# A change to a kernel

A Trainium2 kernel in Tile for eight cores. Each change is traced through the code before it is run; then its result is given, and at the end why.

## The inputs

From the reference program:

~~~python
D_MODEL = 2048
BATCH = 1
SEQ = 256
DEPTH = 1
D_MIX = D_MODEL
CONV_W = D_MIX // 2
CONV_GROUPS = 16
GLA_HEADS = 4
GLA_DV = D_MIX - CONV_W
HEAD_V = GLA_DV // GLA_HEADS
GLA_DK = GLA_DV // 2
HEAD_K = GLA_DK // GLA_HEADS
GATE_RANK = 16
GATE_TAU = 16
CHUNK = 64
CONV_K = 3
D_FF = 5632
EPS = 1e-6
D_IN = 3 * CONV_W + 2 * GLA_DK + 2 * GLA_DV + GATE_RANK
kernel_name = "hybrid_conv_gla_convffn_adaln"
_drawn_inputs = setup_float32
def setup_float32(seed: int = 0) -> dict:
    key = jax.random.key(0)
    ks = jax.random.split(key, 20)
    n = jax.random.normal
    f = jnp.float32
    L = DEPTH
    return {
        "x": n(ks[0], (BATCH, SEQ, D_MODEL), f),
        "c": n(ks[1], (BATCH, D_MODEL), f),
        "w_mod": n(ks[2], (L, D_MODEL, 6 * D_MODEL), f) * (0.5 * D_MODEL ** -0.5),
        "b_mod": 0.01 * n(ks[3], (L, 6 * D_MODEL), f),
        "mix_pre_w": 1.0 + 0.05 * n(ks[4], (L, D_MODEL), f),
        "mix_post_w": 1.0 + 0.05 * n(ks[5], (L, D_MODEL), f),
        "w_in": n(ks[6], (L, D_MODEL, D_IN), f) * D_MODEL ** -0.5,
        "conv_w": n(ks[7], (L, CONV_K, CONV_W), f) * CONV_K ** -0.5,
        "gate_w2": n(ks[8], (L, GATE_RANK, GLA_DK), f) * GATE_RANK ** -0.5,
        "gate_b": 0.01 * n(ks[9], (L, GLA_DK), f),
        "gla_norm_w": 1.0 + 0.05 * n(ks[10], (L, HEAD_V), f),
        "w_out": n(ks[11], (L, D_MIX, D_MODEL), f) * D_MIX ** -0.5,
        "ffn_pre_w": 1.0 + 0.05 * n(ks[12], (L, D_MODEL), f),
        "ffn_post_w": 1.0 + 0.05 * n(ks[13], (L, D_MODEL), f),
        "w_up": n(ks[14], (L, D_MODEL, 2 * D_FF), f) * D_MODEL ** -0.5,
        "ffn_conv_w": n(ks[15], (L, CONV_K, 2 * D_FF), f) * CONV_K ** -0.5,
        "w_down": n(ks[16], (L, D_FF, D_MODEL), f) * D_FF ** -0.5,
    }
def setup_float32(seed=0):
    import zlib
    import numpy as np
    out = dict(_drawn_inputs(seed))
    spreads = {}
    factors = {'b_mod': 3.431,
     'mix_post_w': 3.486,
     'gate_b': 8.0,
     'gla_norm_w': 7.809,
     'ffn_pre_w': 2.985,
     'ffn_post_w': 3.92}
    for name, (base, spread) in spreads.items():
        noise = np.random.default_rng([zlib.crc32(name.encode()), seed]).standard_normal(out[name].shape)
        drawn = base * np.exp(spread * noise) if base else spread * noise
        out[name] = __import__('jax').numpy.asarray(drawn.astype(out[name].dtype))
    for name, factor in factors.items():
        out[name] = (out[name] * factor).astype(out[name].dtype)
    return out
def setup_inputs():
    return {k: jnp.asarray(v).astype(jnp.bfloat16) for k, v in setup_float32(0).items()}
~~~

## The kernel

This version passes the check below. Parts that the changes do not touch are left out, as marked.

~~~python
import numpy as np
import ml_dtypes
import concourse.bass as bass
import concourse.tile as tile
from concourse import mybir
BF = mybir.dt.bfloat16
F32 = mybir.dt.float32
ALU = mybir.AluOpType
ACTF = mybir.ActivationFunctionType
EPS = 1e-6
D = 2048
DFF = 5632
GROUPS = [list(range(8))]
QK_SCALE = 128.0 ** -0.5
def input_shard_spec():
    return {
        "w_out": (None, ("core_a", "core_b", "hbm"), None),
        "w_down": (None, ("core_a", "core_b", "hbm"), None),
    }
def _level_masks():
    j = np.arange(128)[:, None]
    i = np.arange(128)[None, :]
    m = np.zeros((128, 8, 128), np.float32)
    for l in range(7):
        b = 1 << l
        m[:, l + 1, :] = (i // (2 * b) == j // (2 * b)) & ((i // b) % 2 == 1) & ((j // b) % 2 == 0)
    m[:, 0, :] = i == j
    return (m * QK_SCALE).astype(ml_dtypes.bfloat16)
def kernel(tc, ins, outs):
    nc = tc.nc
    out = outs[0]
    V, S, P, G = nc.vector, nc.scalar, nc.tensor, nc.gpsimd
    ET = mybir.EngineType
    ident_d = nc.inline_tensor(np.eye(128, dtype=ml_dtypes.bfloat16), "ident")
    masks_d = nc.inline_tensor(_level_masks(), "lvmasks")
    sel = np.zeros((128, 240), np.float32)
    sel[np.arange(128), 112 + np.arange(128) % 16] = 1.0
    sel_d = nc.inline_tensor(sel.astype(ml_dtypes.bfloat16), "selsum")
    blk = (np.arange(128)[:, None] % 16 == np.arange(128)[None, :] % 16).astype(np.float32)
    blk_d = nc.inline_tensor(blk, "blkones")
    flag = np.zeros((8, 128, 1), np.int32)
    flag[4:] = 1
    flag_d = nc.inline_tensor(flag, "glaflag")
    from contextlib import ExitStack
    with ExitStack() as es:
        wp = es.enter_context(tc.tile_pool(name="wp", bufs=1))
        t8 = es.enter_context(tc.tile_pool(name="t8", bufs=3))
        cp = es.enter_context(tc.tile_pool(name="cp", bufs=1))
        mp = es.enter_context(tc.tile_pool(name="mp", bufs=2))
        rp = es.enter_context(tc.tile_pool(name="rp", bufs=1))
        ps = es.enter_context(tc.tile_pool(name="ps", bufs=4, space=bass.MemoryType.PSUM))
        mA_rx = rp.tile([128, 8, 4], F32, name="mA_rx")
        wa_rx = rp.tile([128, 8, 32], BF, name="wa_rx")
        mB_rx = rp.tile([128, 8, 2], F32, name="mB_rx")
        mS_rx = rp.tile([128, 8, 2], F32, name="mS_rx")
        mH_rx = rp.tile([128, 8, 2], F32, name="mH_rx")
        mC_rx = rp.tile([128, 8, 2], F32, name="mC_rx")
        y_rx = [rp.tile([128, 8, 256], BF, name=f"y_rx{i}") for i in range(2)]
        h_rx = rp.tile([128, 16, 256], BF, name="h_rx")
        f_rx = [t[:].rearrange("p a b -> p (a b)") for t in y_rx]
        hh_rx = [h_rx[:, 8 * i:8 * i + 8, :] for i in range(2)]
        shared = [mA_rx[:], wa_rx[:], mB_rx[:], mS_rx[:], mH_rx[:], mC_rx[:], h_rx[:]] + [t[:] for t in y_rx]
        cc = es.enter_context(tc.collective(replica_groups=GROUPS, shared_outs=shared, sems=20))
        sems = iter(cc.sems)
        es.enter_context(tc.manual_schedule(engines={ET.PE, ET.Activation, ET.SP, ET.DVE, ET.Pool}))
        def send(dst, src, **kw):
            sm = next(sems)
            inc = cc.remote_dma_broadcast_einops(dst, src, remote_sem=sm, **kw)
            cc.wait_inc(sm, inc, acquire=[dst])
        def allgather(dst, src):
            send(dst, src, repeat="R p f -> S p R f")
        chain = []
        depth = [4]
        SYNC = mybir.DependencyInfo(mybir.DependencyClass.Sync, mybir.DependencyReason.DATA)
        todo = []
        held = []
        def load(dst, src):
            todo.append((dst, src))
        def hold(inst):
            held.append(inst)
        def issue(n=1000):
            for dst, src in todo[:n]:
                i = nc.sync.dma_start(out=dst, in_=src)
                if len(chain) >= depth[0]:
                    tc.add_manual_dep(i.ins, chain[-depth[0]].ins.name, SYNC, reason="pace")
                while held:
                    tc.add_manual_dep(i.ins, held.pop().ins.name, SYNC, reason="send first")
                chain.append(i)
            del todo[:n]
        def small(dst, src):
            return nc.sync.dma_start(out=dst, in_=src)
        epsc = cp.tile([128, 1], F32, name="epsc")
        G.memset(epsc[:], EPS)
        def rsqrt(dst, src, scale=1.0):
            S.activation(dst, src, ACTF.Ln, bias=epsc[0:dst.shape[0], :], scale=scale)
            return S.activation(dst, dst, ACTF.Exp, scale=-0.5)
        def bank(tag="b", bufs=4):
            return ps.tile([128, 512], F32, tag=tag, name=tag, bufs=bufs)
        def joint():
            S.preload_act_table_set("natural_log_exp_and_others")
        def silu_set():
            S.preload_act_table(ACTF.Silu)
        ident = cp.tile([128, 128], BF, name="ident")
        identf = cp.tile([128, 128], F32, name="identf")
        masks = cp.tile([128, 8, 128], BF, name="masks")
        selt = cp.tile([128, 240], BF, name="selt")
        blkt = cp.tile([128, 128], F32, name="blkt")
        isgla = cp.tile([128, 1], mybir.dt.int32, name="isgla")
        crow = cp.tile([128, 16], BF, name="crow")
        cact = cp.tile([128, 16], BF, name="cact")
        browA = cp.tile([1, 512], BF, name="browA")
        browB = cp.tile([1, 4, 256], BF, name="browB")
        one1 = cp.tile([1, 1], BF, name="one1")
        onesD = cp.tile([128, 128], BF, name="onesD")
        onesH = cp.tile([128, 128], BF, name="onesH")
        vr1 = cp.tile([16, 128], BF, name="vr1")
        vrows = cp.tile([56, 128], BF, name="vrows")
        frows = cp.tile([40, 128], BF, name="frows")
        vecs = cp.tile([128, 96], F32, name="vecs")
        prew = cp.tile([128, 16], F32, name="prew")
        gw = cp.tile([32, 128], BF, name="gw")
        xown = cp.tile([32, 2048], BF, name="xown")
        alr = cp.tile([32, 256], BF, name="alr")
        act = cp.tile([128, 6, 256], BF, name="act")
        wA = wp.tile([128, 16, 512], BF, tag="mAC", name="wA")
        wB = wp.tile([128, 16, 768], BF, tag="mBwd", name="wB")
        win = wp.tile([128, 12544], BF, tag="winwg", name="win")
# ... lines 128 to 133 left out
        wout = wp.tile([128, 2, 2048], BF, name="wout")
        x_sb = t8.tile([128, 2, 2048], BF, tag="t8", name="x_sb")
        S_sb = cp.tile([128, 8, 2, 128], BF, name="S_sb")
        V.memset(S_sb[:, 0:2, :, :], 0.0)
        wsrc = S_sb[:, 0:2, :, :].rearrange("p a b c -> p (a b c)")
        def warm(n):
            bd = ps.tile([128, 512], F32, tag="tr", name="warm", bufs=2)
            for _ in range(n):
                P.matmul(bd[:], wsrc[:, 0:128], wsrc, start=True, stop=True)
# ... lines 143 to 147 left out
        S.dma_start(out=crow[:], in_=ins["c"][0].rearrange("(p k) -> p k", k=16))
        S.dma_start(out=ident[:], in_=ident_d[:, :])
        pid = nc.sync.partition_id()
# ... lines 151 to 156 left out
        mod = ins["w_mod"][0].rearrange("(p k) n -> p k n", k=16)
        bmod = ins["b_mod"]
# ... lines 159 to 179 left out
        S.dma_start(out=vr1[:], in_=rows("mix_pre_w"))
# ... lines 181 to 185 left out
        issue(2)
        def gsmall(dst, src):
            G.dma_start(out=dst, in_=src)
        def smalls():
# ... lines 190 to 204 left out
        def smalls2():
            for h in range(2):
                gsmall(xown[16 * h:16 * h + 16, :], ins["x"][0][bass.ds(gp * 16 + 128 * h, 16), :])
            for g in range(2):
                gsmall(frows[15 * g:15 * g + 15, :],
                       fcw[:, bass.ds(gp * 704 + g * DFF, 640)].rearrange("k (t p) -> k t p", p=128))
                gsmall(frows[30:33, 64 * g:64 * g + 64], fcw[:, bass.ds(gp * 704 + g * DFF + 640, 64)])
        xn = t8.tile([128, 2, 2048], BF, tag="t8", name="xn")
        sq = t8.tile([128, 2, 2048], BF, tag="t8", name="sq")
        ssx = cp.tile([128, 2], F32, name="ssx")
        rsx = cp.tile([128, 2], F32, name="rsx")
        ssp = cp.tile([128, 2, 2], F32, name="ssp")
        XC = 1152
        ca = cp.tile([128, 16], F32, name="ca")
        cb = cp.tile([128, 16], F32, name="cb")
        def silu_c():
            S.activation(ca[:], crow[:], ACTF.Abs)
            S.activation(ca[:], ca[:], ACTF.Exp, scale=-1.0)
            S.activation(ca[:], ca[:], ACTF.Ln, bias=1.0)
            V.scalar_tensor_tensor(cb[:], crow[:], 0.0, ca[:], ALU.min, ALU.subtract)
            S.activation(cb[:], cb[:], ACTF.Exp)
            V.tensor_tensor(cact[:], cb[:], crow[:], ALU.mult)
# ... lines 227 to 235 left out
        xnT = t8.tile([128, 16, 256], BF, tag="t8", name="xnT")
        def mod_cols(w, c0, brow, ncol, krange, acc):
            for k in krange:
                if k == 0:
                    for j in range(ncol):
                        P.matmul(acc[:, j:j + 1], brow(j), one1[:], start=(j == 0), stop=False, skip_group_check=True)
                for j in range(ncol):
                    P.matmul(acc[:, j:j + 1], w[:, k, c0 + j * 128:c0 + (j + 1) * 128], cact[:, k:k + 1],
                             start=False, stop=(k == 15), skip_group_check=True)
        def mod_res(acc, ncol, nm):
            res = cp.tile([128, ncol], F32, name=nm)
            i = (S.copy if nm in ("mB", "mS", "mH") else V.tensor_copy)(res[:], acc[:, 0:ncol])
            return res, i
        warm(20)
        bv1 = ps.tile([128, 16], BF, tag="s", name="trv1", bufs=2)
# ... lines 251 to 254 left out
        for h in range(2):
            for q in range(4):
                b = ps.tile([128, 4, 128], BF, tag=("tr", "s")[q // 2], name="tr", bufs=2)
# ... lines 258 to 274 left out
        def late_vectors(rows_, c0, n):
            bv = ps.tile([128, 96], BF, tag="tr", name="trv", bufs=2)
            P.transpose(bv[:, 0:n], rows_[:], ident[0:n, 0:n])
            V.tensor_copy(vecs[:, c0:c0 + n], bv[:, 0:n])
        xT = cp.tile([128, 2, 2, 8, 16], F32, name="xT")
        def own_x():
            bx = bank()
            for j in range(2):
                for c in range(8):
                    t, pos = 2 * c + j, 8 * j + c
                    P.matmul(bx[:, pos * 32:(pos + 1) * 32], xown[:, t * 128:(t + 1) * 128], ident[0:32, 0:32],
                             start=True, stop=True)
            return lambda: S.copy(xT[:].rearrange("p h a b c -> p (a b) h c"),
                                  bx[:].rearrange("p (q h c) -> p q h c", h=2, c=16))
        warm(5)
        preA = cp.tile([128, 16], F32, name="preA")
# ... lines 291 to 293 left out
        hT = t8.tile([128, 16, 256], BF, tag="t8", name="hT")
        for t in range(16):
            if t % 3 == 2:
                S.activation(hT[:, t, :], xnT[:, t, :], ACTF.Identity, bias=shm[:, t:t + 1], scale=preA[:, t:t + 1])
            else:
                V.tensor_scalar(hT[:, t, :], xnT[:, t, :], preA[:, t:t + 1], shm[:, t:t + 1], ALU.mult, ALU.add)
        def proj(dst, w, c0, m):
            for k in range(16):
                P.matmul(dst, w[:, k, c0:c0 + m], hT[:, k, :], start=(k == 0), stop=(k == 15))
                yield
        def run(g, n=1000):
            for _ in range(n):
                if next(g, 0) == 0:
                    return
        def seq(*gs):
            for g in gs:
                for _ in g:
                    yield 1
# ... lines 312 to 315 left out
        def alr_mm(k):
            for h in range(2):
                P.matmul(ba[:, h * 16:(h + 1) * 16], hT[:, k, h * 128:(h + 1) * 128], wa[:, k, :],
                         start=(k == 0 and h == 0), stop=(k == 15), skip_group_check=True)
# ... lines 320 to 322 left out
        alt = cp.tile([128, 32], BF, name="alt")
        V.tensor_copy(alt[:], ba[:, 0:32])
        bat = ps.tile([16, 256], BF, tag="tr", name="bat", bufs=2)
# ... lines 326 to 331 left out
        z = t8.tile([128, 256], F32, tag="m2", name="z", bufs=6)
        zn = t8.tile([128, 256], F32, tag="m2", name="zn", bufs=6)
        ga = cp.tile([128, 256], F32, name="ga")
        qk = cp.tile([128, 2, 256], BF, name="qk")
# ... lines 336 to 341 left out
        kq = cp.tile([128, 256], BF, name="kq")
# ... lines 343 to 347 left out
        def projh(b, w, h, k0):
            for k in range(k0, k0 + 8):
                for t in range(2):
                    P.matmul(b[:, t * 128:(t + 1) * 128], w[:, k, t * 128:(t + 1) * 128],
                             hT[:, k, h * 128:(h + 1) * 128], start=(k == 0 and t == 0), stop=(k == 15),
                             skip_group_check=True)
                    yield 1
        pv = [[projh(b1[h], w1, h, k0) for k0 in (0, 8)] for h in range(2)]
        pr = [[projh(b2[h], w2, h, k0) for k0 in (0, 8)] for h in range(2)]
        qp = cp.tile([128, 256], BF, name="qp")
        vc = cp.tile([128, 2, 256], BF, name="vc")
        vt = cp.tile([128, 2, 256], BF, name="vt")
        Ts = [ga]
        V.tensor_tensor(qp[:], qk[:, 0, :], ga[:], ALU.mult)
        T0 = cp.tile([128, 128], F32, name="T0")
# ... lines 363 to 365 left out
        lev = [ps.tile([128, 2, 2, 128], F32, tag="s", name=f"lev{i}", bufs=2) for i in range(4)]
        def smm(l, lhs, rhs):
            for h in range(2):
                P.matmul(lev[l // 2][:, l % 2, h, :], lhs[:, h * 128:(h + 1) * 128],
                         rhs[:, h * 128:(h + 1) * 128], start=True, stop=True)
        def half(h):
            return slice(h * 128, h * 128 + 128)
        def pair_view(b):
            return b[:, 0:256].rearrange("p (t s) -> p t s", t=2)
        def v_tok(h):
            bt = ps.tile([128, 2, 128], BF, tag="tr", name="trvt", bufs=2)
            for t in range(2):
                P.transpose(bt[:, t, :], vc[:, t, half(h)], ident[:])
            S.copy(vt[:, h, :], bt[:].rearrange("p a b -> p (a b)"))
        drip = seq(pv[0][0], pv[0][1], pr[0][0], pr[0][1], pv[1][0], pv[1][1], pr[1][0], pr[1][1])
        sr = cp.tile([128, 2, 256], BF, name="sr")
        u = t8.tile([128, 2, 256], F32, tag="m2", name="u", bufs=6)
        cv = t8.tile([128, 2, 256], F32, tag="m2", name="cv", bufs=6)
        bos = []
        osq = cp.tile([128, 512], BF, name="osq")
        bss = [None, None]
        rso = cp.tile([128, 256], F32, name="rso")
        og = cp.tile([128, 2, 256], BF, name="og")
        yg = cp.tile([128, 2, 256], BF, name="yg")
        y = cp.tile([128, 2, 256], BF, name="y")
        ysend = [t8.tile([128, 8, 16, 16], BF, tag="ys", name=f"ys{i}", bufs=2) for i in range(2)]
        S128 = cp.tile([128, 128], BF, name="S128")
        def conv_in(h):
            hs = half(h)
            V.tensor_tensor(u[:, :, hs], vc[:, :, hs], pair_view(b2[h]), ALU.mult)
        def conv_mix(h):
            lo, hs = h * 128, half(h)
            for t, E in ((1, G), (0, V)):
                E.tensor_scalar(cv[:, t, hs], u[:, t, hs], vecs[:, 54 + t:55 + t], None, ALU.mult)
            for t in range(2):
                for sft, kk in ((1, 1), (2, 0)):
                    a = max(lo, sft)
                    V.scalar_tensor_tensor(cv[:, t, a:lo + 128], u[:, t, a - sft:lo + 128 - sft],
                                           vecs[:, 50 + 2 * kk + t:51 + 2 * kk + t], cv[:, t, a:lo + 128],
                                           ALU.mult, ALU.add)
        def conv_out(h):
            hs = half(h)
            G.tensor_tensor(y[:, :, hs], qk[:, :, hs], cv[:, :, hs], ALU.mult)
# ... lines 409 to 411 left out
        for l in range(7):
# ... lines 413 to 424 left out
            B = 1 << l
# ... lines 426 to 431 left out
            if 0 < l < 6:
                T2 = cp.tile([128, nb], F32, name=f"T{l}")
# ... lines 434 to 439 left out
        def gate_mix(h):
            for d in range(2):
                V.scalar_tensor_tensor(og[:, d, half(h)], bos[h][:, d * 128:(d + 1) * 128],
                                       vecs[:, 48 + d:49 + d], sr[:, d, half(h)], ALU.mult, ALU.mult)
        def gla_mix(h):
            hs = half(h)
            V.tensor_tensor(yg[:, :, hs], og[:, :, hs], rso[:, hs].unsqueeze(1).to_broadcast([128, 2, 128]), ALU.mult)
            V.copy_predicated(y[:, :, hs], isgla[:].unsqueeze(2).to_broadcast([128, 2, 128]), yg[:, :, hs])
        def attend(h, ds=(0, 1)):
            for d in ds:
                o_ = bos[h][:, d * 128:(d + 1) * 128]
                for l in range(8):
                    P.matmul(o_, vt[:, h, d * 128:(d + 1) * 128], S_sb[:, l, h, :], start=(l == 0),
                             stop=(l == 7 and h == 0))
                if h == 1:
                    P.matmul(o_, vt[:, 0, d * 128:(d + 1) * 128], S128[:], start=False, stop=True)
            if 1 in ds:
                S.activation(osq[:, h * 256:(h + 1) * 256], bos[h][:, 0:256], ACTF.Square)
        def norm(h):
            norm_mm(h)
            norm_rs(h)
        def norm_mm(h):
            bss[h] = ps.tile([128, 512], F32, tag="tr", name="bss", bufs=2)
            for d in range(2):
                P.matmul(bss[h][:, 0:128], onesH[:], osq[:, h * 256 + d * 128:h * 256 + (d + 1) * 128],
                         start=(d == 0), stop=(d == 1))
        def norm_rs(h):
            rsqrt(rso[:, half(h)], bss[h][:, 0:128])
        def w_out(h, qs, on_act):
            for q in qs:
                b = ps.tile([128, 512], F32, tag="tr", name="wob", bufs=2) if q % 2 else bank()
                for a in range(4):
                    pos = 4 * q + a
                    dt_ = 2 * (pos % 8) + pos // 8
                    for f in range(2):
                        P.matmul(b[:, a * 128:(a + 1) * 128], wout[:, f, dt_ * 128:(dt_ + 1) * 128], y[:, f, half(h)],
                                 start=(f == 0), stop=(f == 1))
                dst = ysend[h][:, :, 4 * q:4 * q + 4, :].rearrange("p r a t -> p a r t")
                src = b[:].rearrange("p (a r t) -> p a r t", a=4, t=16)
                i = (S.copy if q in on_act else V.tensor_copy)(dst, src)
            return i
        def y_send(h):
            send(y_rx[h][:], ysend[h][:].rearrange("p r a b -> p r (a b)"), rearrange="R p S f -> S p R f")
        def mod_ag(c0, q, nm, rx, tag):
            acc = bank(tag, 4 if tag == "b" else 2)
            mod_cols(wB, c0, lambda j: browB[0:1, q, j * 128:(j + 1) * 128], 2, range(16), acc)
            res, i = mod_res(acc, 2, nm)
            allgather(rx[:], res[:])
            return i
# ... lines 489 to 496 left out
        b128 = ps.tile([128, 512], F32, tag="tr", name="b128", bufs=2)
        P.matmul(b128[:, 0:128], kq[:, 0:128], qp[:, 128:256], start=True, stop=True)
        gate_mix(0)
        gla_mix(0)
        S.activation(S128[:], b128[:, 0:128], ACTF.Copy, scale=QK_SCALE)
        silu_set()
        run(drip, 8)
        mod_ag(0, 0, "mB", mB_rx, "tr")
        w_out(0, (0, 1), (0,))
        hold(w_out(0, (2, 3), (2,)))
        y_send(0)
        S.copy(vc[:, :, half(1)], pair_view(b1[1]))
        run(drip, 8)
        v_tok(1)
        run(drip)
        attend(1, (0,))
        S.activation(sr[:, :, half(1)], pair_view(b2[1]), ACTF.Silu)
        joint()
        conv_in(1)
        conv_mix(1)
        conv_out(1)
        wdn = wp.tile([128, 6, 2048], BF, tag="mBwd", name="wdn")
        wug = wp.tile([128, 16, 704], BF, tag="winwg", name="wug")
        wuv = wp.tile([128, 16, 704], BF, name="wuv")
        wC = wp.tile([128, 16, 256], BF, tag="mAC", name="wC")
        wu = ins["w_up"][0].rearrange("(k p) n -> p k n", p=128)
        for c0, c1, st in ((0, 384, 4), (384, 704, 4)):
            for k in range(0, 16, st):
                load(wuv[:, k:k + st, c0:c1], wu[:, k:k + st, bass.ds(pid * 704 + DFF + c0, c1 - c0)])
                load(wug[:, k:k + st, c0:c1], wu[:, k:k + st, bass.ds(pid * 704 + c0, c1 - c0)])
        wd = ins["w_down"][0]
        for f in range(5):
            load(wdn[:, f, :], wd[f * 128:(f + 1) * 128, :])
        for p in range(2):
            load(wdn[64 * p:64 * p + 64, 5, :].rearrange("p (c q n) -> p c q n", q=2, n=512)[:, :, p, :],
                 wd[640:704, :].rearrange("p (c q n) -> p c q n", q=2, n=512)[:, :, p, :])
        for i in range(2):
            load(wC[:, 8 * i:8 * i + 8, :], mod[:, 8 * i:8 * i + 8, bass.ds(pid * 256 + 10240, 256)])
        issue(1 + 3)
        v3 = lambda ap: ap.rearrange("p (a b) -> p a b", b=16)
        bc_d = lambda t_: t_[:].rearrange("p a b -> p (a b)").unsqueeze(2).to_broadcast([128, 16, 16])
        bc_t = lambda ap: ap.unsqueeze(1).to_broadcast([128, 16, 16])
        jc = lambda ap: ap.rearrange("p c j -> p j c")
        vjc = lambda c0: vecs[:, c0:c0 + 16].rearrange("p (c j) -> p j c", j=2)
        gm = cp.tile([128, 2, 8], F32, name="gm")
        f2A = cp.tile([128, 2, 8], F32, name="f2A")
        shf = cp.tile([128, 2, 8], F32, name="shf")
        x1 = [cp.tile([128, 16, 16], F32, name=f"x1{h}") for h in range(2)]
        x1t = [cp.tile([128, 256], F32, name=f"x1t{h}") for h in range(2)]
        def square(src, tag):
            s2 = cp.tile([128, 16, 16], BF, name=f"s2{tag}")
            S.activation(s2[:], src, ACTF.Square)
            return s2
        def rms(s2, tag):
            bs = ps.tile([128, 512], F32, tag="tr", name="rms", bufs=2)
            for t in range(16):
                P.matmul(bs[:, 0:16], onesD[:], s2[:, t, :], start=(t == 0), stop=(t == 15))
            rs = cp.tile([128, 16], F32, name=f"rs{tag}")
            rs_last.append(rsqrt(rs[:], bs[:, 0:16]))
            return rs
        rs_last = []
        def y_sum(h):
            b = ps.tile([128, 512], F32, tag="tr", name="ysum", bufs=2) if h else bank()
            for s in range(8):
                P.matmul(b[:, 0:256], ident[:], y_rx[h][:, s, :], start=(s == 0), stop=(s == 7))
            s2 = square(v3(b[:, 0:256]), f"y{h}")
            V.tensor_tensor(x1[h][:], v3(b[:, 0:256]), bc_d(gm), ALU.mult)
            return s2
        def x_mid(h, ry):
            X = x1[h][:]
            V.tensor_tensor(X, X, bc_t(ry[:]), ALU.mult)
            i = V.tensor_tensor(X, X, xT[:, h, :, :, :].rearrange("p a b c -> p (a b) c"), ALU.add)
            return square(X, f"x{h}"), i
        def h_pre(h):
            h2 = t8.tile([128, 16, 16], F32, tag="m2", name="h2", bufs=6)
            V.tensor_tensor(h2[:], x1[h][:], bc_d(f2A), ALU.mult)
            return h2
        def h_out(h, h2, r2):
            h2b = cp.tile([128, 16, 16], BF, name=f"h2b{h}")
            hold(V.tensor_tensor(h2[:], h2[:], bc_t(r2[:]), ALU.mult))
            V.tensor_tensor(h2b[:], h2[:], bc_d(shf), ALU.add)
            allgather(hh_rx[h], h2b[:].rearrange("p a b -> p (a b)"))
        V.tensor_tensor(gm[:], jc(mB_rx[:]), vjc(0), ALU.mult)
        sy = y_sum(0)
        attend(1, (1,))
# ... lines 582 to 591 left out
        gla_mix(1)
        V.scalar_tensor_tensor(f2A[:], jc(mS_rx[:]), 1.0, vjc(16), ALU.add, ALU.mult)
        h2 = h_pre(0)
        V.tensor_copy(shf[:], jc(mH_rx[:]))
        h_out(0, h2, rx)
        held.clear()
        hold(w_out(1, (0, 1, 2, 3), (0, 1, 2, 3)))
# ... lines 599 to 602 left out
        def resid(h):
            bt1 = ps.tile([128, 512], F32, tag="tr", name="bt1", bufs=2)
            for j in range(2):
                P.matmul(bt1[:, j * 128:(j + 1) * 128], x1[h][:, j * 8:(j + 1) * 8, :].rearrange("p c t -> p (c t)"),
                         identf[:], start=True, stop=True)
            S.copy(x1t[h][:], bt1[:, 0:256])
        kpos = lambda k: (k % 2) * 8 + k // 2
        def hk(k, h):
            p_ = kpos(k)
            return h_rx[:, 8 * h:8 * h + 8, p_ * 16:(p_ + 1) * 16]
        def taps(w0, step_):
            return [vecs[:, w0 + step_ * i:w0 + step_ * i + 1] for i in range(3)]
        def conv_taps(a_, src, first, wv):
            n = a_.shape[-1]
            for sft, w in ((1, wv[1]), (2, wv[0])):
                o = sft if first else 0
                V.scalar_tensor_tensor(a_[:, o:], src[:, 2 + o - sft:2 + n - sft] if not first else src[:, 0:n - sft],
                                       w, a_[:, o:], ALU.mult, ALU.add)
        up_banks = [None] * 6
        def up_mm(t, k, h):
            lo = h * 128
            b = up_banks[t]
            st = dict(start=(k == 0 and h == 0), stop=(k == 15), skip_group_check=True)
            if t < 5:
                P.matmul(b[:, lo:lo + 128], wug[:, k, t * 128:(t + 1) * 128], hk(k, h), **st)
                st["start"] = False
                P.matmul(b[:, 256 + lo:384 + lo], wuv[:, k, t * 128:(t + 1) * 128], hk(k, h), **st)
            else:
                P.matmul(b[0:64, lo:lo + 128], wug[:, k, 640:704], hk(k, h), **st)
                P.matmul(b[64:128, lo:lo + 128], wuv[:, k, 640:704], hk(k, h), **st)
        def up_gate(t, h):
            b = up_banks[t]
            wg = taps(56 + t, 5) if t < 5 else taps(86, 1)
            wv = taps(71 + t, 5)
            full = h is None
            n = 256 if full else 128
            hs = slice(0, 256) if full else half(h)
            first = full or h == 0
            ag = mp.tile([128, 256], F32, name="ag")[:, 0:n]
            av = mp.tile([128, 256], F32, name="av")[:, 0:n]
            if full:
                sg_, sv_ = b[:, 0:256], b[:, 256:512]
                S.activation(ag, sg_, ACTF.Copy, scale=wg[2])
                S.activation(av, sv_, ACTF.Copy, scale=wv[2])
            else:
                raw = mp.tile([128, 2, 130], F32, name="raw")
                bv = b[:].rearrange("p (g n) -> p g n", g=2)
                m = 2 if t < 5 else 1
                lo = 0 if h == 0 else 126
                w_ = 128 if h == 0 else 130
                S.copy(raw[:, 0:m, 0:w_], bv[:, 0:m, lo:lo + w_])
                sg_, sv_ = raw[:, 0, :], raw[:, 1, :]
                S.activation(ag, sg_[:, w_ - 128:w_], ACTF.Copy, scale=wg[2])
                if t < 5:
                    S.activation(av, sv_[:, w_ - 128:w_], ACTF.Copy, scale=wv[2])
            conv_taps(ag, sg_, first, wg)
            if t < 5:
                conv_taps(av, sv_, first, wv)
                S.activation(ag, ag, ACTF.Silu)
                V.tensor_tensor(act[:, t, hs], ag, av, ALU.mult)
            else:
                S.activation(av[64:128, :], ag[0:64, :], ACTF.Silu)
                V.tensor_tensor(act[64:128, 5, hs], av[64:128, :], ag[64:128, :], ALU.mult)
                S.copy(act[0:64, 5, hs], act[64:128, 5, hs])
        up_banks[0:4] = [bank() for _ in range(4)]
        up_banks[4:6] = [bank("s", 2) for _ in range(2)]
        for k in range(16):
            if k == 4:
# ... lines 671 to 674 left out
            if k == 11:
                rx = rms(sx, "x1")
                h_out(1, h_pre(1), rx)
                issue()
            for t in range(3):
                up_mm(t, k, 0)
        resid(0)
        resid(1)
        small(selt[:], sel_d[:, :])
        small(blkt[:], blk_d[:, :])
        small(browB[:, 3, :], bmod[:, bass.ds(pid * 256 + 10240, 256)])
        silu_set()
        for t in range(3):
            for k in range(16):
                up_mm(t, k, 1)
            up_gate(t, None)
        for t in range(3, 6):
            for k in range(16):
# ... lines 693 to 699 left out
        fsend = [t8.tile([128, 2048], BF, tag="ys", name=f"fs{c}", bufs=2) for c in range(2)]
        gfB = cp.tile([128, 256], F32, name="gfB")
        dbank = {}
        def down_mm(h, c, fs):
            if (h, c) not in dbank:
                dbank[h, c] = bank()
            for f in fs:
                P.matmul(dbank[h, c][:], act[:, f, h * 128:(h + 1) * 128], wdn[:, f, c * 512:(c + 1) * 512],
                         start=(c % 2 == 0 and f == 0), stop=(c % 2 == 1 and f == 4))
        def down_tail(h, c):
            dbank[h, c + 1] = bank()
            for p in range(2):
                ro = slice(64 * p, 64 * p + 64)
                P.matmul(dbank[h, c + p][:], act[ro, 5, h * 128:(h + 1) * 128],
                         wdn[ro, 5, (c + p) * 512:(c + p + 1) * 512], start=(p == 1), stop=(p == 0),
                         tile_position=(64 * p, 0))
        def down_out(h, c):
            b = dbank[h, c]
            m = c * 512 + 256
            V.tensor_copy(fsend[h][:, c * 512:m], b[:, 0:256])
            return S.copy(fsend[h][:, m:(c + 1) * 512], b[:, 256:512])
        def down(h, c):
            down_mm(h, c, range(5))
            if c % 2 == 0:
                down_tail(h, c)
            return down_out(h, c)
        def fx(h, c0, c1):
            send(f_rx[h][:, c0 * 512:c1 * 512], fsend[h][:, c0 * 512:c1 * 512], rearrange="R (S t) f -> S (R t) f")
        gfp = cp.tile([128, 2, 8], F32, name="gfp")
        gfl = t8.tile([128, 2, 8, 16], F32, tag="m2", name="gfl", bufs=6)
        def mod_c():
            accC = ps.tile([128, 512], F32, tag="tr", name="accC", bufs=2)
            mod_cols(wC, 0, lambda j: browB[0:1, 3, j * 128:(j + 1) * 128], 2, range(16), accC)
            mC, _ = mod_res(accC, 2, "mC")
            allgather(mC_rx[:], mC[:])
        def gf_mid():
            V.tensor_tensor(gfp[:], jc(mC_rx[:]), vjc(32), ALU.mult)
            V.tensor_copy(gfl[:], gfp[:].unsqueeze(3).to_broadcast([128, 2, 8, 16]))
        def gfprep():
            bgf = ps.tile([128, 512], F32, tag="tr", name="bgf", bufs=2)
            for j in range(2):
                P.matmul(bgf[:, j * 128:(j + 1) * 128], gfl[:, j, :, :].rearrange("p c t -> p (c t)"), identf[:],
                         start=True, stop=True)
            S.copy(gfB[:], bgf[:, 0:256])
        def zsum(h, b, cs):
            for c in cs:
                i = c // 2
                o = 112 - 16 * (c % 2)
                P.matmul(b[32 * i:32 * i + 32, 0:256], selt[:, o:o + 32], f_rx[h][:, c * 256:(c + 1) * 256],
                         start=(c % 2 == 0), stop=(c % 2 == 1), tile_position=(0, 32 * i))
        def final_a(h, bz):
            fsq = cp.tile([128, 256], BF, name=f"fsq{h}")
            ssf = cp.tile([128, 1], F32, name=f"ssf{h}")
            S.activation(fsq[:], bz[:, 0:256], ACTF.Square, accum_out=ssf[:])
            zg = t8.tile([128, 256], F32, tag="m2", name="zg", bufs=6)
            V.tensor_tensor(zg[:], bz[:, 0:256], gfB[:], ALU.mult)
            return ssf, zg
        def final_b(h, ssf, zg, parts):
            bst = bank()
            P.matmul(bst[:, 0:1], blkt[:], ssf[:], start=True, stop=True)
            rsf = cp.tile([128, 1], F32, name=f"rsf{h}")
            rsqrt(rsf[:], bst[:, 0:1], 1.0 / D)
            fin = cp.tile([128, 256], BF, name=f"fin{h}")
            V.scalar_tensor_tensor(fin[:], zg[:], rsf[:], x1t[h][:], ALU.mult, ALU.add)
            o_rx = hh_rx[h]
            n = 8 // parts
            for i in range(parts):
                cs = slice(i * n, i * n + n)
                send(o_rx[:, cs, :], fin[i * n * 16:(i + 1) * n * 16, :].rearrange_multi_partition("(c t) f -> c t f", c=n),
                     repeat="R c t f -> S (R t) c f")
            def store(after):
                for i in range(parts):
                    cs = slice(i * n, i * n + n)
                    st = (nc.sync, nc.scalar)[i].dma_start(
                        out=out[0, h * 128:(h + 1) * 128, i * n * 256:(i + 1) * n * 256].rearrange(
                            "t (c f) -> t c f", c=n),
                        in_=o_rx[:, cs, :])
                    if after is not None:
                        tc.add_manual_dep(st.ins, after.ins.name, SYNC, reason="exchange first")
            return store
        down(0, 0)
        mod_c()
        down(0, 1)
        fx(0, 0, 2)
        down(0, 2)
        fx(0, 2, 3)
        gf_mid()
        down(0, 3)
        fx(0, 3, 4)
        gfprep()
        down(1, 0)
        fx(1, 0, 1)
        bz0 = bank("s", 2)
        zsum(0, bz0, range(8))
        sa = final_a(0, bz0)
        down_mm(1, 1, (0, 1, 2))
        storeA = final_b(0, *sa, 1)
        down_mm(1, 1, (3, 4))
        down_out(1, 1)
        fx(1, 1, 2)
        down(1, 2)
        fx(1, 2, 3)
        last = down(1, 3)
        fx(1, 3, 4)
        storeA(last)
        bz1 = bank("s", 2)
        zsum(1, bz1, range(8))
        sb = final_a(1, bz1)
        final_b(1, *sb, 2)(None)
~~~

## The check

Each version is built for the chip and then run in the instruction-level simulator with its race detector on. The run must end, and the outputs must be finite and agree with the reference within bounds. A version can fail by a data race, a semaphore race, a deadlock, NaN or inf, wrong values, a read of memory that it has not written, or a refusal by the build. The simulator fills memory that was never written with NaN and refuses most reads of bytes that still belong to an earlier tile. Tile gives a tile its slot at its first write; tiles of one tag take their slots in the order in which the code first writes them, while other ready work may be reordered; a deadlock over slots is found when the kernel is built.

## Change 1, to the kernel above

~~~diff
--- before.py
+++ after.py
@@ -33,11 +33,13 @@
     ET = mybir.EngineType
     ident_d = nc.inline_tensor(np.eye(128, dtype=ml_dtypes.bfloat16), "ident")
     masks_d = nc.inline_tensor(_level_masks(), "lvmasks")
-    sel = np.zeros((128, 240), np.float32)
-    sel[np.arange(128), 112 + np.arange(128) % 16] = 1.0
+    sel = np.zeros((128, 96), np.float32)
+    sel[np.arange(128), 16 + 8 * (np.arange(128) // 64) + np.arange(128) % 8] = 1.0
+    sel[np.arange(128), 64 + 16 * (np.arange(128) // 64) + np.arange(128) % 8] = 1.0
     sel_d = nc.inline_tensor(sel.astype(ml_dtypes.bfloat16), "selsum")
     blk = (np.arange(128)[:, None] % 16 == np.arange(128)[None, :] % 16).astype(np.float32)
-    blk_d = nc.inline_tensor(blk, "blkones")
+    blk8 = (np.arange(128)[:, None] % 8 == np.arange(64)[None, :] % 8).astype(np.float32)
+    blk_d = nc.inline_tensor(np.concatenate([blk, blk8], 1), "blkones")
     flag = np.zeros((8, 128, 1), np.int32)
     flag[4:] = 1
     flag_d = nc.inline_tensor(flag, "glaflag")
@@ -103,8 +105,8 @@
         ident = cp.tile([128, 128], BF, name="ident")
         identf = cp.tile([128, 128], F32, name="identf")
         masks = cp.tile([128, 8, 128], BF, name="masks")
-        selt = cp.tile([128, 240], BF, name="selt")
-        blkt = cp.tile([128, 128], F32, name="blkt")
+        selt = cp.tile([128, 96], BF, name="selt")
+        blkt = cp.tile([128, 192], F32, name="blkt")
         isgla = cp.tile([128, 1], mybir.dt.int32, name="isgla")
         crow = cp.tile([128, 16], BF, name="crow")
         cact = cp.tile([128, 16], BF, name="cact")
@@ -524,15 +526,20 @@
             for k in range(0, 16, st):
                 load(wuv[:, k:k + st, c0:c1], wu[:, k:k + st, bass.ds(pid * 704 + DFF + c0, c1 - c0)])
                 load(wug[:, k:k + st, c0:c1], wu[:, k:k + st, bass.ds(pid * 704 + c0, c1 - c0)])
+            if c0 == 0:
+                for i in range(2):
+                    load(wC[:, 8 * i:8 * i + 8, :],
+                         mod[:, 8 * i:8 * i + 8, bass.ds(pid * 256 + 10240, 256)])
         wd = ins["w_down"][0]
         for f in range(5):
             load(wdn[:, f, :], wd[f * 128:(f + 1) * 128, :])
         for p in range(2):
             load(wdn[64 * p:64 * p + 64, 5, :].rearrange("p (c q n) -> p c q n", q=2, n=512)[:, :, p, :],
                  wd[640:704, :].rearrange("p (c q n) -> p c q n", q=2, n=512)[:, :, p, :])
-        for i in range(2):
-            load(wC[:, 8 * i:8 * i + 8, :], mod[:, 8 * i:8 * i + 8, bass.ds(pid * 256 + 10240, 256)])
         issue(1 + 3)
+        small(selt[:], sel_d[:, :])
+        small(blkt[:], blk_d[:, :])
+        small(browB[:, 3, :], bmod[:, bass.ds(pid * 256 + 10240, 256)])
         v3 = lambda ap: ap.rearrange("p (a b) -> p a b", b=16)
         bc_d = lambda t_: t_[:].rearrange("p a b -> p (a b)").unsqueeze(2).to_broadcast([128, 16, 16])
         bc_t = lambda ap: ap.unsqueeze(1).to_broadcast([128, 16, 16])
@@ -542,7 +549,7 @@
         f2A = cp.tile([128, 2, 8], F32, name="f2A")
         shf = cp.tile([128, 2, 8], F32, name="shf")
         x1 = [cp.tile([128, 16, 16], F32, name=f"x1{h}") for h in range(2)]
-        x1t = [cp.tile([128, 256], F32, name=f"x1t{h}") for h in range(2)]
+        x1t = cp.tile([128, 256], F32, name="x1t")
         def square(src, tag):
             s2 = cp.tile([128, 16, 16], BF, name=f"s2{tag}")
             S.activation(s2[:], src, ACTF.Square)
@@ -594,18 +601,35 @@
         h2 = h_pre(0)
         V.tensor_copy(shf[:], jc(mH_rx[:]))
         h_out(0, h2, rx)
+        def parts2(nm, src, blocks):
+            o = t8.tile([128, 2, 256], BF, tag="m2", name=nm, bufs=6)
+            dst = [o[:, i, :].rearrange("p (v a b) -> p a v b", v=blocks, a=16) for i in range(2)]
+            src = src.rearrange("p a (v b) -> p a v b", v=blocks)
+            G.tensor_copy(dst[0], src)
+            G.tensor_tensor(dst[1], src, dst[0], ALU.subtract)
+            return o
         held.clear()
+        xs = [parts2("xs0", x1[0][:], 1)]
         hold(w_out(1, (0, 1, 2, 3), (0, 1, 2, 3)))
         y_send(1)
         issue(6)
         late_vectors(frows, 56, 40)
         warm(4)
-        def resid(h):
-            bt1 = ps.tile([128, 512], F32, tag="tr", name="bt1", bufs=2)
+        def rows_of(dst, o, c0, m, step=1):
             for j in range(2):
-                P.matmul(bt1[:, j * 128:(j + 1) * 128], x1[h][:, j * 8:(j + 1) * 8, :].rearrange("p c t -> p (c t)"),
-                         identf[:], start=True, stop=True)
-            S.copy(x1t[h][:], bt1[:, 0:256])
+                for i in range(2):
+                    a = c0 + j * m * step
+                    P.matmul(dst[:, j * 128:(j + 1) * 128], o[:, i, a:a + m * step:step], ident[:],
+                             start=(i == 0), stop=(i == 1))
+        def resid0():
+            bt = ps.tile([128, 512], F32, tag="tr", name="bt1", bufs=2)
+            rows_of(bt[:], xs[0], 0, 128)
+            S.copy(x1t[:], bt[:, 0:256])
+        def resid1():
+            bt = ps.tile([128, 512], F32, tag="tr", name="bt1", bufs=2)
+            for v in range(2):
+                rows_of(bt[0:64, v * 256:(v + 1) * 256], xs[1], 128 * v, 64)
+            S.copy(x1tB[:].rearrange("p a b -> p (a b)"), bt[0:64, :])
         kpos = lambda k: (k % 2) * 8 + k // 2
         def hk(k, h):
             p_ = kpos(k)
@@ -630,6 +654,10 @@
             else:
                 P.matmul(b[0:64, lo:lo + 128], wug[:, k, 640:704], hk(k, h), **st)
                 P.matmul(b[64:128, lo:lo + 128], wuv[:, k, 640:704], hk(k, h), **st)
+        def blocked(ap):
+            return ap.rearrange("p (h v r t) -> p h r v t", v=2, r=8, t=8)
+        def tok4(ap):
+            return ap.rearrange("p (h r v t) -> p h r v t", v=2, r=8, t=8)
         def up_gate(t, h):
             b = up_banks[t]
             wg = taps(56 + t, 5) if t < 5 else taps(86, 1)
@@ -659,11 +687,16 @@
             if t < 5:
                 conv_taps(av, sv_, first, wv)
                 S.activation(ag, ag, ACTF.Silu)
-                V.tensor_tensor(act[:, t, hs], ag, av, ALU.mult)
+                V.tensor_tensor(blocked(act[:, t, hs]), tok4(ag), tok4(av), ALU.mult)
             else:
                 S.activation(av[64:128, :], ag[0:64, :], ACTF.Silu)
-                V.tensor_tensor(act[64:128, 5, hs], av[64:128, :], ag[64:128, :], ALU.mult)
+                V.tensor_tensor(blocked(act[64:128, 5, hs]), tok4(av[64:128, :]), tok4(ag[64:128, :]), ALU.mult)
                 S.copy(act[0:64, 5, hs], act[64:128, 5, hs])
+        def mod_c():
+            accC = ps.tile([128, 512], F32, tag="tr", name="accC", bufs=2)
+            mod_cols(wC, 0, lambda j: browB[0:1, 3, j * 128:(j + 1) * 128], 2, range(16), accC)
+            mC, _ = mod_res(accC, 2, "mC")
+            allgather(mC_rx[:], mC[:])
         up_banks[0:4] = [bank() for _ in range(4)]
         up_banks[4:6] = [bank("s", 2) for _ in range(2)]
         for k in range(16):
@@ -676,13 +709,13 @@
                 rx = rms(sx, "x1")
                 h_out(1, h_pre(1), rx)
                 issue()
+                xs.append(parts2("xs1", x1[1][:], 2))
             for t in range(3):
                 up_mm(t, k, 0)
-        resid(0)
-        resid(1)
-        small(selt[:], sel_d[:, :])
-        small(blkt[:], blk_d[:, :])
-        small(browB[:, 3, :], bmod[:, bass.ds(pid * 256 + 10240, 256)])
+        x1tB = t8.tile([64, 2, 256], F32, tag="m2", name="x1tB", bufs=6)
+        resid0()
+        mod_c()
+        resid1()
         silu_set()
         for t in range(3):
             for k in range(16):
@@ -698,7 +731,8 @@
             up_gate(t, 1)
         joint()
         fsend = [t8.tile([128, 2048], BF, tag="ys", name=f"fs{c}", bufs=2) for c in range(2)]
-        gfB = cp.tile([128, 256], F32, name="gfB")
+        gfA = cp.tile([128, 256], F32, name="gfA")
+        gfB = t8.tile([64, 256], F32, tag="m2", name="gfB", bufs=6)
         dbank = {}
         def down_mm(h, c, fs):
             if (h, c) not in dbank:
@@ -713,96 +747,118 @@
                 P.matmul(dbank[h, c + p][:], act[ro, 5, h * 128:(h + 1) * 128],
                          wdn[ro, 5, (c + p) * 512:(c + p + 1) * 512], start=(p == 1), stop=(p == 0),
                          tile_position=(64 * p, 0))
-        def down_out(h, c):
-            b = dbank[h, c]
-            m = c * 512 + 256
-            V.tensor_copy(fsend[h][:, c * 512:m], b[:, 0:256])
-            return S.copy(fsend[h][:, m:(c + 1) * 512], b[:, 256:512])
-        def down(h, c):
-            down_mm(h, c, range(5))
+        def evac(dst, b):
+            n = dst.shape[-1] // 2
+            V.tensor_copy(dst[:, 0:n], b[:, 0:n])
+            return S.copy(dst[:, n:], b[:, n:2 * n])
+        def down(c):
+            down_mm(0, c, range(5))
             if c % 2 == 0:
-                down_tail(h, c)
-            return down_out(h, c)
-        def fx(h, c0, c1):
-            send(f_rx[h][:, c0 * 512:c1 * 512], fsend[h][:, c0 * 512:c1 * 512], rearrange="R (S t) f -> S (R t) f")
+                down_tail(0, c)
+            return evac(fsend[0][:, c * 512:(c + 1) * 512], dbank[0, c][:])
+        def fx(c0, c1):
+            send(f_rx[0][:, c0 * 512:c1 * 512], fsend[0][:, c0 * 512:c1 * 512], rearrange="R (p S t) f -> S (p R t) f", sizes={"p": 2, "t": 8})
+        def down_b(b, v, s_, fs, c0, n):
+            for f in fs:
+                for p in range(2):
+                    ro = slice(0, 128) if f < 5 else slice(64 * p, 64 * p + 64)
+                    co = (2 * s_ + p) * 512 + c0
+                    P.matmul(b[64 * p:64 * p + 64, 0:n],
+                             act[ro, f, 128 + 64 * v:192 + 64 * v],
+                             wdn[ro, f, co:co + n], start=(f == 0), stop=(f == 5), skip_group_check=True,
+                             tile_position=(0 if f < 5 else 64 * p, 64 * p))
+        def fpos(v, s_):
+            return slice((2 * v + s_) * 512, (2 * v + s_ + 1) * 512)
+        def fx_b(v, s_):
+            o = fpos(v, s_)
+            send(f_rx[1][:, o], fsend[1][:, o], rearrange="R (p S t) f -> S (p R t) f", sizes={"p": 2, "t": 8})
         gfp = cp.tile([128, 2, 8], F32, name="gfp")
-        gfl = t8.tile([128, 2, 8, 16], F32, tag="m2", name="gfl", bufs=6)
-        def mod_c():
-            accC = ps.tile([128, 512], F32, tag="tr", name="accC", bufs=2)
-            mod_cols(wC, 0, lambda j: browB[0:1, 3, j * 128:(j + 1) * 128], 2, range(16), accC)
-            mC, _ = mod_res(accC, 2, "mC")
-            allgather(mC_rx[:], mC[:])
         def gf_mid():
             V.tensor_tensor(gfp[:], jc(mC_rx[:]), vjc(32), ALU.mult)
-            V.tensor_copy(gfl[:], gfp[:].unsqueeze(3).to_broadcast([128, 2, 8, 16]))
+            return parts2("gfl", gfp[:].rearrange("p a b -> p (a b)").unsqueeze(2).to_broadcast([128, 16, 16]), 1)
         def gfprep():
             bgf = ps.tile([128, 512], F32, tag="tr", name="bgf", bufs=2)
-            for j in range(2):
-                P.matmul(bgf[:, j * 128:(j + 1) * 128], gfl[:, j, :, :].rearrange("p c t -> p (c t)"), identf[:],
-                         start=True, stop=True)
-            S.copy(gfB[:], bgf[:, 0:256])
-        def zsum(h, b, cs):
-            for c in cs:
+            rows_of(bgf[:], gfl, 0, 128)
+            S.copy(gfA[:], bgf[:, 0:256])
+            bgf = ps.tile([128, 512], F32, tag="tr", name="bgf", bufs=2)
+            rows_of(bgf[0:64, :], gfl, 0, 64, 2)
+            S.copy(gfB[:], bgf[0:64, 0:256])
+        def zsum(b):
+            for c in range(8):
                 i = c // 2
-                o = 112 - 16 * (c % 2)
-                P.matmul(b[32 * i:32 * i + 32, 0:256], selt[:, o:o + 32], f_rx[h][:, c * 256:(c + 1) * 256],
+                o = 16 - 16 * (c % 2)
+                P.matmul(b[32 * i:32 * i + 32, 0:256], selt[:, o:o + 32], f_rx[0][:, c * 256:(c + 1) * 256],
                          start=(c % 2 == 0), stop=(c % 2 == 1), tile_position=(0, 32 * i))
-        def final_a(h, bz):
-            fsq = cp.tile([128, 256], BF, name=f"fsq{h}")
-            ssf = cp.tile([128, 1], F32, name=f"ssf{h}")
-            S.activation(fsq[:], bz[:, 0:256], ACTF.Square, accum_out=ssf[:])
-            zg = t8.tile([128, 256], F32, tag="m2", name="zg", bufs=6)
-            V.tensor_tensor(zg[:], bz[:, 0:256], gfB[:], ALU.mult)
+        def zsum_b(b, v):
+            for s_ in range(2):
+                for n in range(2):
+                    o = (2 * v + s_) * 512 + n * 256
+                    P.matmul(b[32 * s_:32 * s_ + 32, 0:256], selt[:, 64 - 8 * n:96 - 8 * n], f_rx[1][:, o:o + 256],
+                             start=(n == 0), stop=(n == 1), tile_position=(0, 32 * s_))
+        def final_a(nm, bz, m, gf):
+            fsq = cp.tile([128, 256], BF, name=f"fsq{min(nm, 1)}")[0:m, :]
+            ssf = cp.tile([128, 1], F32, name=f"ssf{nm}")[0:m, :]
+            S.activation(fsq, bz[0:m, 0:256], ACTF.Square, accum_out=ssf)
+            zg = t8.tile([128, 256], F32, tag="m2", name="zg", bufs=6)[0:m, :]
+            V.tensor_tensor(zg, bz[0:m, 0:256], gf, ALU.mult)
             return ssf, zg
-        def final_b(h, ssf, zg, parts):
+        def final_b(nm, ssf, zg, blk_, xt, o_rx, dst):
+            m = zg.shape[0]
             bst = bank()
-            P.matmul(bst[:, 0:1], blkt[:], ssf[:], start=True, stop=True)
-            rsf = cp.tile([128, 1], F32, name=f"rsf{h}")
-            rsqrt(rsf[:], bst[:, 0:1], 1.0 / D)
-            fin = cp.tile([128, 256], BF, name=f"fin{h}")
-            V.scalar_tensor_tensor(fin[:], zg[:], rsf[:], x1t[h][:], ALU.mult, ALU.add)
-            o_rx = hh_rx[h]
-            n = 8 // parts
-            for i in range(parts):
-                cs = slice(i * n, i * n + n)
-                send(o_rx[:, cs, :], fin[i * n * 16:(i + 1) * n * 16, :].rearrange_multi_partition("(c t) f -> c t f", c=n),
-                     repeat="R c t f -> S (R t) c f")
-            def store(after):
-                for i in range(parts):
-                    cs = slice(i * n, i * n + n)
-                    st = (nc.sync, nc.scalar)[i].dma_start(
-                        out=out[0, h * 128:(h + 1) * 128, i * n * 256:(i + 1) * n * 256].rearrange(
-                            "t (c f) -> t c f", c=n),
-                        in_=o_rx[:, cs, :])
-                    if after is not None:
-                        tc.add_manual_dep(st.ins, after.ins.name, SYNC, reason="exchange first")
+            P.matmul(bst[0:m, 0:1], blk_, ssf, start=True, stop=True)
+            rsf = cp.tile([128, 1], F32, name=f"rsf{nm}")[0:m, :]
+            rsqrt(rsf, bst[0:m, 0:1], 1.0 / D)
+            fin = cp.tile([128, 256], BF, name=f"fin{nm}")
+            V.scalar_tensor_tensor(fin[0:m, :], zg, rsf, xt, ALU.mult, ALU.add)
+            send(o_rx, fin[0:m, :].rearrange_multi_partition("(c t) f -> c t f", c=8), repeat="R c t f -> S (R t) c f")
+            def store(after=None):
+                st = nc.sync.dma_start(out=dst, in_=o_rx)
+                if after is not None:
+                    tc.add_manual_dep(st.ins, after.ins.name, SYNC, reason="exchange first")
             return store
-        down(0, 0)
-        mod_c()
-        down(0, 1)
-        fx(0, 0, 2)
-        down(0, 2)
-        fx(0, 2, 3)
-        gf_mid()
-        down(0, 3)
-        fx(0, 3, 4)
+        def final_c(v, ssf, zg):
+            return final_b(1 + v, ssf, zg, blkt[0:64, 128:192], x1tB[:, v, :], hh_rx[1][64 * v:64 * v + 64, :, :],
+                           out[0, 128:256, :].rearrange("(r t) (c f) -> r t c f", t=16, c=8)[:, 8 * v:8 * v + 8, :, :])
+        down(0)
+        down(1)
+        fx(0, 2)
+        gfl = gf_mid()
+        down(2)
+        fx(2, 3)
+        down(3)
+        fx(3, 4)
         gfprep()
-        down(1, 0)
-        fx(1, 0, 1)
+        bb = bank()
+        down_b(bb, 0, 0, range(6), 0, 512)
+        evac(fsend[1][:, fpos(0, 0)], bb[:])
+        fx_b(0, 0)
         bz0 = bank("s", 2)
-        zsum(0, bz0, range(8))
-        sa = final_a(0, bz0)
-        down_mm(1, 1, (0, 1, 2))
-        storeA = final_b(0, *sa, 1)
-        down_mm(1, 1, (3, 4))
-        down_out(1, 1)
-        fx(1, 1, 2)
-        down(1, 2)
-        fx(1, 2, 3)
-        last = down(1, 3)
-        fx(1, 3, 4)
+        zsum(bz0)
+        sa = final_a(0, bz0, 128, gfA[:])
+        bb = bank()
+        down_b(bb, 0, 1, range(6), 0, 512)
+        evac(fsend[1][:, fpos(0, 1)], bb[:])
+        fx_b(0, 1)
+        storeA = final_b(0, *sa, blkt[:, 0:128], x1t[:], hh_rx[0],
+                         out[0, 0:128, :].rearrange("t (c f) -> t c f", c=8))
+        bb = bank()
+        down_b(bb, 1, 0, range(6), 0, 512)
+        evac(fsend[1][:, fpos(1, 0)], bb[:])
+        fx_b(1, 0)
+        bb = [bank(), bank()]
+        o = fpos(1, 1).start
+        down_b(bb[0], 1, 1, range(6), 0, 256)
+        V.tensor_copy(fsend[1][:, o:o + 256], bb[0][:, 0:256])
+        down_b(bb[1], 1, 1, range(6), 256, 256)
+        last = S.copy(fsend[1][:, o + 256:o + 512], bb[1][:, 0:256])
+        fx_b(1, 1)
         storeA(last)
         bz1 = bank("s", 2)
-        zsum(1, bz1, range(8))
-        sb = final_a(1, bz1)
-        final_b(1, *sb, 2)(None)
+        zsum_b(bz1, 0)
+        sb = final_a(1, bz1, 64, gfB[:])
+        storeB = final_c(0, *sb)
+        bz2 = bank("s", 2)
+        zsum_b(bz2, 1)
+        storeB()
+        sb = final_a(2, bz2, 64, gfB[:])
+        final_c(1, *sb)()
~~~

### Trace

1. Hunks in order.
- `sel` becomes 96 columns, `blk_d` 192 columns, with `selt` and `blkt` to match.
- The `wC` loads move up in `todo`. The three `small` loads move to after `issue(1 + 3)`.
- `x1t` becomes one tile for h=0.
- `parts2` (Pool, tag "m2"), `rows_of`, `resid0` and `resid1` are new.
- `blocked`/`tok4` reorder the tokens of `act` in `up_gate`.
- `mod_c` runs before `resid1`. `x1tB` and `gfB` join "m2".
- `down`, `fx`, `down_b`, `fx_b`, `zsum`, `zsum_b`, `final_a/b/c` and the tail order change.

2. Semaphores: does `sems=20` still suffice? The old tail sent `fx` 3 + 4 and finals 1 + 2, which is 10. The new tail sends `fx` 3, `fx_b` 4 and finals 1 + 1 + 1, also 10. `mod_c` is still one allgather, only earlier. The count is unchanged.

3. Token order of h=0. `blocked` puts token r*16+v*8+t at column v*64+r*8+t. `fx` with `"R (p S t) f -> S (p R t) f"`, p=2, t=8, takes rows p*64+S*8+t, which are tokens of r=S. The receiver row is p*64+R*8+t. `sel` has its one at 16+8v+t. Slice `[16:48]` gives rows 8v+t for even c, and `[0:32]` gives 16+8v+t for odd c. The second selector starts at column 64, outside both slices. Row c*16+token matches `x1t` and `gfA`, so h=0 agrees.

4. Token order of h=1. `down_b` writes rows 64p..64p+63 with the 64 tokens of block v, from column block 2s+p. After `fx_b` the row is p*64+R*8+t. `selt[:, 64-8n:96-8n]` maps to 16p+8n+t, for n=0 columns 64..95 and for n=1 columns 56..87. With 32s this is 8*(4s+2p+n)+t = 8c+t. The bytes at `fpos(v, s_)` are written by `evac` before the send, and for (1,1) by the two half copies.
`x1tB`: `parts2(..., 2)` stores at v*128+a*8+b. `rows_of(..., xs[1], 128*v, 64)` takes 128v+64j, 64 columns, that is (c, t). For v=1, j=1 that is 192..255, in range. `gfB` with step 2 takes 0:128:2 and 128:256:2, also (c, t). These values agree.

5. Store of h=1. The destination is `[8,8,8,256]` and the source `hh_rx[1][64v:64v+64]` is `[64,8,256]`. Is the unequal rank accepted? `gsmall(frows[15*g:15*g+15, :], ... "k (t p) -> k t p")` pairs `[15,128]` with `[3,5,128]` in the same manner in the version that builds. Row R*8+t goes to token 16R+8v+t, which is right. `storeB` reads partitions 0..63 while the v=1 exchange writes 64..127, so the bytes are disjoint.

6. "m2" slots, in first-write order over printed lines: z, zn, u, cv, h2(0), xs0, h2(1), xs1, x1tB, gfl, gfB, zg0, zg1, zg2. z, zn, u and cv die before the FFN. xs0 and xs1 die at `resid0` and `resid1`. At the tail, x1tB, gfB and at most three zg are live, which fits six. A wait for a slot is on readers written earlier, so no cycle appears.

7. `mod_c` earlier: `wC` becomes loads 9 and 10. `issue(1 + 3)`, `issue(1)` and `issue(6)` issue eleven in total, the last `wB` load and ten of these, so both are on the queue before the k loop. `browB[:, 3, :]`, `selt` and `blkt` are loaded after the first issue, well before `mod_c`, `zsum` and `final_b`. `wC` takes the slot of `wA`, whose printed use lies earlier. `mod_c` asks for "tr" once the first `bt1` is written; its predecessors are released by reads already written.

8. PSUM groups. In `rows_of` a start at i=0 clears bits over the bank's quadrants, but the previous pair is complete, and cleared bits leave data. In `down_b`, f=0 starts for p=0 and p=1 touch quadrants 0-1 and 2-3, so neither clears the other.
For f=5 the tiles are (0,0) and (64,64), two row tiles writing one bank. Is that a collision? The Trainium skill's PSUM page quotes AWS that different row tiles may not access one bank at once, while its measured collisions are per bank × quadrant. Here the quadrants differ. This remains a possible B, weaker than a certain fault. `wdn` for p holds exactly column blocks with q=p, so the operands are written.

9. New operands on the engines. Pool's `tensor_copy` and `tensor_tensor` in `parts2` use SBUF only, with at most three free dims (a, v, b).
In `up_gate`: `V.tensor_tensor(blocked(act[:, t, hs]), tok4(ag), tok4(av), ALU.mult)`. How many free dims? For a half call the n is 128 and h has size 1: r, v, t, three dims. For `up_gate(t, None)`, t = 0, 1, 2, `hs = slice(0, 256)`, so h=2, r=8, v=2, t=8.
The output steps are h 128, r 8, v 64, t 1. The inputs are steps 128, 16, 8, 1, which fold to one run.

10. Can the output fold? h with r: 128 is not 8*8. r with v: 8 is not 2*64. v with t: 64 is not 8. Four free dims stay. Reordering both sides as h, v, r, t folds the output to one run, but the inputs then have 128, 8, 16, 1, which do not fold. With r, h, v, t the output folds to three, and the inputs 16, 128, 8, 1 remain four. No order fits three on both sides.

11. Is four too many? The Trainium skill's page on DVE scalar operands names the layout `s3s3d3_tt` as three 3-D patterns, and the SBUF page says partitions travel separately as an active-channel count, so 3-D means three steps along the partition. A two-tensor op with four free steps does not fit that layout. ScalarE copies such as the one into `ysend` have three free dims, so no printed instruction exceeds it. The first offending call is `up_gate(0, None)`. Only a builder that splits the instruction would avoid refusal, and no printed line shows one.

12. Weighing. Values, semaphores, slots and stores trace clean. The row-tile pair in one bank is possible but is on separate quadrants. The four-dim `tensor_tensor` is met when the kernel is built, ahead of any run. Forecast: the build refuses the full-width gate multiply; if it were accepted, the version would most likely pass.

Verdict before the run: the build refuses it (chance of passing: 42 in 100).

### Result

The version passed the check.

## Why change 1 passed

A near version was refused by the build:

~~~text
AssertionError: matmul: the stationary operand (lhsT) lowers to [[512, 128], [16, 8], [1, 8]], which must be a [K, M] pattern with exactly one free dimension (got 3 dims including the partition dim); slice or rearrange lhsT so its free dims merge (the compiler back end: "RHS AP can only have one free dimension")
~~~

From that version to this one (the hunks that bear on the fault; 2 others are left out):

~~~diff
--- before.py
+++ after.py
@@ -602,11 +602,13 @@
         V.tensor_copy(shf[:], jc(mH_rx[:]))
         h_out(0, h2, rx)
-        def parts2(src, shape, nm):
-            o = t8.tile([128, 2] + shape, BF, tag="m2", name=nm, bufs=6)
-            G.tensor_copy(o[:, 0], src)
-            G.tensor_tensor(o[:, 1], src, o[:, 0], ALU.subtract)
+        def parts2(nm, src, blocks):
+            o = t8.tile([128, 2, 256], BF, tag="m2", name=nm, bufs=6)
+            dst = [o[:, i, :].rearrange("p (v a b) -> p a v b", v=blocks, a=16) for i in range(2)]
+            src = src.rearrange("p a (v b) -> p a v b", v=blocks)
+            G.tensor_copy(dst[0], src)
+            G.tensor_tensor(dst[1], src, dst[0], ALU.subtract)
             return o
         held.clear()
-        xs = [parts2(x1[0][:], [16, 16], "xs0")]
+        xs = [parts2("xs0", x1[0][:], 1)]
         hold(w_out(1, (0, 1, 2, 3), (0, 1, 2, 3)))
         y_send(1)
@@ -614,18 +616,18 @@
         late_vectors(frows, 56, 40)
         warm(4)
-        def rows_of(dst, o, cols):
-            n = 0
+        def rows_of(dst, o, c0, m, step=1):
             for j in range(2):
                 for i in range(2):
-                    P.matmul(dst[:, j * 128:(j + 1) * 128], o[:, i, j * 8:(j + 1) * 8, cols], ident[:],
+                    a = c0 + j * m * step
+                    P.matmul(dst[:, j * 128:(j + 1) * 128], o[:, i, a:a + m * step:step], ident[:],
                              start=(i == 0), stop=(i == 1))
         def resid0():
             bt = ps.tile([128, 512], F32, tag="tr", name="bt1", bufs=2)
-            rows_of(bt[:], xs[0], slice(0, 16))
+            rows_of(bt[:], xs[0], 0, 128)
             S.copy(x1t[:], bt[:, 0:256])
         def resid1():
             bt = ps.tile([128, 512], F32, tag="tr", name="bt1", bufs=2)
             for v in range(2):
-                rows_of(bt[0:64, v * 256:(v + 1) * 256], xs[1], slice(8 * v, 8 * v + 8))
+                rows_of(bt[0:64, v * 256:(v + 1) * 256], xs[1], 128 * v, 64)
             S.copy(x1tB[:].rearrange("p a b -> p (a b)"), bt[0:64, :])
         kpos = lambda k: (k % 2) * 8 + k // 2
@@ -653,4 +655,8 @@
                 P.matmul(b[0:64, lo:lo + 128], wug[:, k, 640:704], hk(k, h), **st)
                 P.matmul(b[64:128, lo:lo + 128], wuv[:, k, 640:704], hk(k, h), **st)
+        def blocked(ap):
+            return ap.rearrange("p (h v r t) -> p h r v t", v=2, r=8, t=8)
+        def tok4(ap):
+            return ap.rearrange("p (h r v t) -> p h r v t", v=2, r=8, t=8)
         def up_gate(t, h):
             b = up_banks[t]
@@ -682,8 +688,8 @@
                 conv_taps(av, sv_, first, wv)
                 S.activation(ag, ag, ACTF.Silu)
-                V.tensor_tensor(act[:, t, hs], ag, av, ALU.mult)
+                V.tensor_tensor(blocked(act[:, t, hs]), tok4(ag), tok4(av), ALU.mult)
             else:
                 S.activation(av[64:128, :], ag[0:64, :], ACTF.Silu)
-                V.tensor_tensor(act[64:128, 5, hs], av[64:128, :], ag[64:128, :], ALU.mult)
+                V.tensor_tensor(blocked(act[64:128, 5, hs]), tok4(av[64:128, :]), tok4(ag[64:128, :]), ALU.mult)
                 S.copy(act[0:64, 5, hs], act[64:128, 5, hs])
         def mod_c():
@@ -704,5 +710,5 @@
                 h_out(1, h_pre(1), rx)
                 issue()
-                xs.append(parts2(x1[1][:], [16, 16], "xs1"))
+                xs.append(parts2("xs1", x1[1][:], 2))
             for t in range(3):
                 up_mm(t, k, 0)
@@ -759,5 +765,5 @@
                     co = (2 * s_ + p) * 512 + c0
                     P.matmul(b[64 * p:64 * p + 64, 0:n],
-                             act[ro, f, 128:256].rearrange("q (r t) -> q r t", t=16)[:, :, 8 * v:8 * v + 8],
+                             act[ro, f, 128 + 64 * v:192 + 64 * v],
                              wdn[ro, f, co:co + n], start=(f == 0), stop=(f == 5), skip_group_check=True,
                              tile_position=(0 if f < 5 else 64 * p, 64 * p))
@@ -770,12 +776,11 @@
         def gf_mid():
             V.tensor_tensor(gfp[:], jc(mC_rx[:]), vjc(32), ALU.mult)
-            return parts2(gfp[:].rearrange("p a b -> p (a b)").unsqueeze(2).to_broadcast([128, 16, 16]),
-                          [16, 16], "gfl")
+            return parts2("gfl", gfp[:].rearrange("p a b -> p (a b)").unsqueeze(2).to_broadcast([128, 16, 16]), 1)
         def gfprep():
             bgf = ps.tile([128, 512], F32, tag="tr", name="bgf", bufs=2)
-            rows_of(bgf[:], gfl, slice(0, 16))
+            rows_of(bgf[:], gfl, 0, 128)
             S.copy(gfA[:], bgf[:, 0:256])
             bgf = ps.tile([128, 512], F32, tag="tr", name="bgf", bufs=2)
-            rows_of(bgf[0:64, :], gfl, slice(0, 8))
+            rows_of(bgf[0:64, :], gfl, 0, 64, 2)
             S.copy(gfB[:], bgf[0:64, 0:256])
         def zsum(b):
~~~

The near version broke at the stationary operand of the new matmuls. By the near version's message, `lhsT` may have exactly one free dimension.

That run stopped on `[[512, 128], [16, 8], [1, 8]]`. A 512-element row fits the `parts2` tile, `[128, 2] + [16, 16]`, not `act`, whose row is 6*256 = 1536. So the refused operand came from `o[:, i, j * 8:(j + 1) * 8, cols]` with eight columns: likely `resid1`'s `slice(8 * v, 8 * v + 8)`; `gfprep`'s `slice(0, 8)` lowers to the same pattern.

Here `parts2` stores the halves blocked, through `"p (v a b) -> p a v b"`. `rows_of` then takes `o[:, i, a:a + m * step:step]`: 64 adjacent columns for `xs[1]`, and 64 columns at step 2 for `gfl`. Each is one free dimension.

The old `act[ro, f, 128:256]...[:, :, 8 * v:8 * v + 8]` breaks the same rule, though the build stopped without naming it. `blocked`/`tok4` move that reordering to the gate multiply, so `down_b` loads `act[ro, f, 128 + 64 * v:192 + 64 * v]`. The multiply's four free dimensions were accepted.

On a chip (not run), `down_b`'s f=5 pair from two row tiles shares a bank in different quadrants; the pass settles nothing there.

The trace in hindsight. The forecast was wrong. Step 11 took "`s3s3d3_tt` as three 3-D patterns" to be the layout of every `tensor_tensor`. The page says only that this layout is three 3-D patterns and has no immediates, and never that the add/multiply op must use it. The SBUF page, which the same step used for the channel count, names the "4-D tensor layout" in that very sentence: four step/count pairs beside a separate partition count. Step 10 is right that the order as written leaves the output four free dimensions. Its close is false: in the order r, h, v, t the inputs' v and t fold (step 8 over eight elements of step 1), so the inputs come to three as the output does, and an order with three on both sides exists. That no printed instruction had four showed only that the form was new.

Steps 4 and 8 treated `down_b` and `rows_of` for values and banks but never counted the free dimensions of their stationary operands, where the near version was refused. The slices `act[ro, f, 128 + 64 * v:192 + 64 * v]` and `a:a + m * step:step` show one each. Step 8's row-tile doubt stands in the passing version and remains open for a chip. Step 7 leans on a printed use of `wA`, but only its `tile` line is printed, so that point was not shown.

To carry over. When a change reorders columns feeding a matmul, count the stationary operand's free dimensions after folding; outside the DoubleRow perf modes, exactly one is allowed. Do not take one named 3-D layout as the limit of a vector op when the page never says that the op must use it.
